# A change to a kernel

A Trainium2 kernel in raw Bass for eight cores. Each change is traced through the code before it is run; then its result is given, and at the end why.

## The inputs

From the reference program:

~~~python
D_MODEL = 2048
BATCH = 4
SEQ = 4096
DEPTH = 1
HEAD_DIM = 128
N_Q_HEADS = 8
N_KV_HEADS = 2
GQA_GROUP = N_Q_HEADS // N_KV_HEADS
ATTN_WIDTH = N_Q_HEADS * HEAD_DIM
KV_WIDTH = N_KV_HEADS * HEAD_DIM
CONV_WIDTH = D_MODEL - ATTN_WIDTH
CONV_GROUPS = 8
MIX_WIDTH = ATTN_WIDTH + CONV_WIDTH
CONV_K = 3
GRID_W = 64
Q_BLOCK = 128
ROPE_THETA = 10000.0
ROPE_AXIS_DIM = HEAD_DIM // 2
EPS = 1e-6
SPLIT_SIZES = (ATTN_WIDTH, KV_WIDTH, KV_WIDTH, ATTN_WIDTH,
               CONV_WIDTH, CONV_WIDTH, CONV_WIDTH, CONV_WIDTH)
IN_PROJ_WIDTH = sum(SPLIT_SIZES)
kernel_name = "hymba_gqa_axialrope_shortconv_block"
def setup_inputs(seed: int = 0) -> dict:
    key = jax.random.key(seed)
    ks = jax.random.split(key, 10)
    f32 = jnp.float32
    x = jax.random.normal(ks[0], (BATCH, SEQ, D_MODEL), f32)
    norm_in = 1.0 + 0.02 * jax.random.normal(ks[1], (DEPTH, D_MODEL), f32)
    w_in = jax.random.normal(ks[2], (DEPTH, D_MODEL, IN_PROJ_WIDTH), f32) * D_MODEL ** -0.5
    q_norm = 1.0 + 0.02 * jax.random.normal(ks[3], (DEPTH, HEAD_DIM), f32)
    k_norm = 1.0 + 0.02 * jax.random.normal(ks[4], (DEPTH, HEAD_DIM), f32)
    conv_w = jax.random.normal(ks[5], (DEPTH, CONV_K, CONV_WIDTH), f32) * CONV_K ** -0.5
    conv_b = 0.02 * jax.random.normal(ks[6], (DEPTH, CONV_WIDTH), f32)
    w_out = jax.random.normal(ks[7], (DEPTH, MIX_WIDTH, D_MODEL), f32) * MIX_WIDTH ** -0.5
    norm_final = 1.0 + 0.02 * jax.random.normal(ks[8], (D_MODEL,), f32)
    return {"x": x, "norm_in": norm_in, "w_in": w_in, "q_norm": q_norm, "k_norm": k_norm,
            "conv_w": conv_w, "conv_b": conv_b, "w_out": w_out, "norm_final": norm_final}
~~~

## The kernel

This version passes the check below. Parts that the changes do not touch are left out, as marked.

~~~python
import contextlib
import numpy as np
import concourse.bass as bass
import concourse.mybir as mybir
from concourse.bass_utils import run_bass_kernel_spmd
F32 = mybir.dt.float32
BF16 = mybir.dt.bfloat16
AF = mybir.ActivationFunctionType
ALU = mybir.AluOpType
AX = mybir.AxisListType
D = 2048
S = 4096
NB = 4
NCORES = 8
NQH = 8
KC = 16
OWN = 2048
NOT = OWN // 128
NKT = S // 128
NFR = NKT + 1
HALO = 0
NPAIR = NKT // 2
NQB = 4
NBLK = NQH * NQB
NST = 16
NSTEP = NBLK * NST
EPS = 1e-6
OFF_Q, OFF_K, OFF_V, OFF_GA, OFF_CB, OFF_CC, OFF_CX, OFF_GC = 0, 1024, 1280, 1536, 2560, 3584, 4608, 5632
SQ128 = float(np.sqrt(128.0))
CC, CX, CB, GC = 0, 1, 2, 3
def last_front(p):
    return 2 * p + 2
N1 = 32
CONV = [(CC, 0), (CX, 0), (CC, 1), (CX, 1), (CB, 0), (GC, 0), (CC, 2), (CX, 2), (CB, 1), (GC, 1),
        (CC, 3), (CX, 3), (CB, 2), (GC, 2), (CB, 3), (GC, 3)]
CONV += [(4 * j + kind, b) for j in range(1, 7) for kind in (CC, CX, CB, GC) for b in range(4)]
CONV += [(28 + kind, b) for kind in (CC, CX) for b in range(4)]
CONV += [(30, 0), (30, 1), (31, 0), (30, 2), (31, 1), (30, 3), (31, 2), (31, 3)]
CONV_AT = {slot: n for n, slot in enumerate(CONV)}
NCONV = len(CONV)
S1_COUNT = {4: 1, 5: 1, 17: 2, 18: 2, 19: 2}
S1_COUNT.update({f: 1 for f in list(range(8, 17)) + list(range(20, NFR))})
S1_FIRST = {f: sum(S1_COUNT.get(i, 0) for i in range(f)) for f in range(-1, NFR)}
S1_HALO = {5: 0, 23: 1}
def s1_slots(f):
    return range(S1_FIRST[f], S1_FIRST[f] + S1_COUNT.get(f, 0))
def w_home(wi):
    return wi % 4 if wi < 8 else wi % 2
def w_load_no(wi):
    return wi // 4 + 1 if wi < 8 else 3 + (wi - 8) // 2
def w_prev(wi):
    return wi - 4 if wi < 10 else wi - 2
NSLOT = [4] * 4 + [3] * 26 + [2, 0]
SLOT0 = [N1 + sum(NSLOT[:k]) for k in range(NBLK + 1)]
NSEG = [NSLOT[k] + (2 if k + 1 < NBLK else 0) for k in range(NBLK)]
SEG0 = [sum(NSEG[:k]) for k in range(NBLK + 1)]
def fill_upto(k, s):
    n = NSEG[k] * 8
    return 0 if s == 0 or n == 0 else 4 + (n - 4) * (s - 1) // (NST - 1)
def after_seg(k, seg):
    return [s for s in range(NST + 1) if fill_upto(k, s) >= 8 * (seg + 1)][0] if seg < NSEG[k] else NST
def seg_bank(k, seg):
    return 6 + (SEG0[k] + seg) % 2
def slot_block(n):
    return [k for k in range(NBLK) if SLOT0[k] <= n < SLOT0[k + 1]][0]
def conv_bank(n):
    if n < N1:
        return 6 + n % 2
    k = slot_block(n)
    i = n - SLOT0[k]
    return seg_bank(k, 1 if i == 0 else i + 2)
HALO_IN = {}
for _n in range(N1, NCONV):
    _k, _wi = slot_block(_n), CONV[_n][0]
    if _n - SLOT0[_k] == 2 and _wi % 4 in (CC, CX) and _wi not in HALO_IN.values():
        HALO_IN[_k] = _wi
def count_before(n, kind):
    return len([1 for wi, b in CONV[:n] if wi % 4 == kind])
def build_program():
    nc = bass.Bass("TRN2", target_bir_lowering=False)
    def din(name, shape, dt=F32):
        return nc.dram_tensor(name, list(shape), dt, kind="ExternalInput").ap()
    x_own = din("x_own", [OWN, D])
    x_oth = din("x_oth", [OWN, D])
    x_halo = din("x_halo", [2, D])
    wkv_d = din("wkv", [4, 128, 2048])
# ... lines 87 to 99 left out
    y = nc.dram_tensor("y", [OWN, D], F32, kind="ExternalOutput").ap()
    def sb(name, shape, dt=F32):
        return nc.alloc_sbuf_tensor(name, list(shape), dt)
    KT = sb("KT", [128, 2, S], BF16)
    V1 = sb("V1", [128, 2, NKT, 130], BF16)
    HN = sb("HN", [128, NQB, KC, 512], BF16)
    HH = sb("HH", [128, KC, 2], BF16)
    MIX = sb("MIX", [128, KC, OWN], BF16)
    PG = sb("PG", [128, 4, 1024], BF16)
    GT = sb("GT", [128, 2, 512], F32)
    OGQ = sb("OGQ", [128, 2, 512], BF16)
    QT0 = sb("QT0", [128, 512], BF16)
    WQA = sb("WQA", [128, 2, 2048], BF16)
    WR = sb("WR", [128, 2, 2048], BF16)
    U = sb("U", [128, OWN + 2], F32)
    QN = sb("QN", [128, 512], F32)
    RA = sb("RA", [128, 2, 256], F32)
    QB = sb("QB", [128, 4, 128], BF16)
    TAB = sb("TAB", [128, 4, 2, 64], F32)
    GQ = sb("GQ", [128, 128], F32)
    JNK = sb("JNK", [128, 2, 128], BF16)
    IDENT = sb("IDENT", [128, 128], BF16)
    SMALL = sb("SMALL", [128, 62], F32)
    PS = nc.alloc_psum_tensor("PS", [128, 8, 512], F32)
    RSC, RS4 = SMALL[:, 0:4], SMALL[:, 4:12]
    RL = SMALL[:, 12:20]
    NEGB, SM, MHALF = SMALL[:, 20:21], SMALL[:, 21:24], SMALL[:, 24:28]
    UHC = SMALL[:, 28:30]
    CONVW, CONVB = SMALL[:, 30:54], SMALL[:, 54:62]
    def flat_f32(view):
        return view.rearrange("p a b -> p (a b)").bitcast(F32)
    XS01 = flat_f32(MIX[:, 0:4, :])
    XS = [XS01[:, 0:2048], XS01[:, 2048:4096], flat_f32(WQA[:, :, :])]
    XH = flat_f32(PG[:, :, :])
    HNB = [MIX[:, 4, :], MIX[:, 5, :]]
    SQJ = MIX[:, 9, :]
    GB = flat_f32(MIX[:, 10:12, :])
    WKV = MIX[:, 12:16, :].rearrange("p a b -> p (a b)").rearrange("p (k c) -> p k c", k=KC)
    HNO = [PG[:, 2 * i:2 * i + 2, :].rearrange("p a b -> p (a b)").rearrange("p (k c) -> p k c", k=KC)
           for i in range(2)]
    QT = [QT0[:, :], OGQ[:, 1, :]]
    OG = OGQ[:, 0, :].rearrange("p (t d) -> p t d", t=4)
    TABK = [OGQ[:, i, :].bitcast(F32).rearrange("p (t c f) -> p t c f", t=2, c=2) for i in range(2)]
    GK = QT0[:, 0:256].bitcast(F32)
    PT = [PG[:, i, :].rearrange("p (a b) -> p a b", a=2) for i in range(3)]
    GATE = [GT[:, 0, :], PG[:, 3, :].bitcast(F32)]
    TC = GT[:, 1, :]
    WQ = WQA[:, 0, :].rearrange("p (k c) -> p k c", k=KC)
    WGA = WQA[:, 1, :].rearrange("p (k c) -> p k c", k=KC)
    WCF = [WR[:, 0, :], WR[:, 1, :], MIX[:, 6, :], MIX[:, 7, :]]
    WC = [w.rearrange("p (k c) -> p k c", k=KC) for w in WCF]
    V0 = V1[:, 0, :, :].rearrange("p a b -> p (a b)")
    WOUT = [KT[:, 0, 0:D], KT[:, 0, D:2 * D], V0[:, 0:D], V0[:, D:2 * D]]
# ... lines 153 to 155 left out
    GFIN = U[:, 0:2048]
    XO = [flat_f32(WR[:, :, :]), flat_f32(WQA[:, :, :]), flat_f32(PG[:, :, :])]
    OSJ = GT[:, :, :].rearrange("p a b -> p (a b)").bitcast(BF16)
    def x_src(f):
        if f == HALO:
            return x_halo[:, :], 2
        if f <= NOT:
            return x_own[(f - 1) * 128:f * 128, :], 128
        t = f - 1 - NOT
        return x_oth[t * 128:(t + 1) * 128, :], 128
    def x_buf(f):
        return XH if f == HALO else XS[(f - 1) % 3]
    def wait_x(eng, f):
        if f == HALO:
            eng.wait_ge(d_xh, 16)
        else:
            eng.wait_ge(d_x[(f - 1) % 3], 16 * ((f - 1) // 3 + 1))
    def rows(f):
        return 2 if f == HALO else 128
    def hn_dst(f, k0):
        if f == HALO:
            return HH[:, k0:k0 + 8, :]
        if f <= NOT:
            o = f - 1
            return HN[:, o // 4, k0:k0 + 8, (o % 4) * 128:(o % 4 + 1) * 128]
        return HNO[f % 2][:, k0:k0 + 8, :]
    def kv_banks(p):
        return 2 * (p % 2)
    with contextlib.ExitStack() as es:
        def sem(name):
            return es.enter_context(nc.semaphore(name))
# ... lines 187 to 193 left out
        d_tabq = sem("d_tabq")
        d_wc = [sem("d_wc%d" % i) for i in range(4)]
        d_wq = sem("d_wq")
        d_wga = sem("d_wga")
# ... lines 198 to 214 left out
        a_sq = sem("act_front_sq")
        a_ht = sem("act_hn")
        a_ssq = sem("act_qk_sq")
        a_v = sem("act_v")
# ... lines 219 to 240 left out
        v_mc = sem("dve_mix_c")
# ... lines 242 to 250 left out
        def wait_conv_read(eng, n):
            wi, b = CONV[n]
            j, kind = divmod(wi, 4)
            eng.wait_ge(conv_read[kind], 4 * j + b + 1)
        def wait_halo_read(eng, wi):
            eng.wait_ge(a_uh if wi % 4 == CC else v_halo, wi // 4 + 1)
        def wait_conv_done(eng, n):
            wi, b = CONV[n]
            j, kind = divmod(wi, 4)
            eng.wait_ge(s_conv[kind], 4 * j + b + 1)
        block = es.enter_context(nc.Block())
        @block.sync
        def _(sp):
            def load_x(f):
                src, n = x_src(f)
                if f >= 4:
                    sp.wait_ge(v_hn, f - 2)
                done = d_xh if f == HALO else d_x[(f - 1) % 3]
                sp.dma_start(out=x_buf(f)[0:n, :], in_=src).then_inc(done, 16)
            def load_tabk(p):
                if p >= 2:
                    sp.wait_ge(v_qb, p - 1)
                sp.dma_start(out=TABK[p % 2], in_=tabk_d[p]).then_inc(d_tabk[p % 2], 16)
            def load_tabq(k):
                qb = k % NQB
                if k > 0:
                    sp.wait_ge(v_qb, NPAIR + k)
                sp.dma_start(out=TAB[:, :, :, :], in_=tabq_d[qb]).then_inc(d_tabq, 16)
            def load_xo(t):
                if t >= 3:
                    sp.wait_ge(d_y[t % 3], 16 * (t // 3))
                sp.dma_start(out=XO[t % 3], in_=x_own[t * 128:(t + 1) * 128, :]).then_inc(d_xo[t % 3], 16)
# ... lines 283 to 289 left out
            for f in range(4, NFR):
# ... lines 291 to 293 left out
                if f == 6:
                    load_tabk(1)
                if f >= 10 and f % 2 == 0:
                    load_tabk((f - 6) // 2)
            load_tabk(NPAIR - 2)
            load_tabk(NPAIR - 1)
            load_tabq(0)
            for k in range(1, NBLK):
                load_tabq(k)
            sp.wait_ge(s_ga, NBLK)
            load_xo(1)
            sp.wait_ge(s_conv[GC], 32)
            load_xo(0)
            sp.wait_ge(v_mc, 32)
            sp.dma_start(out=GFIN, in_=gfin_d).then_inc(d_gfin, 16)
            sp.wait_ge(v_og, NBLK)
            load_xo(2)
            for t in range(NOT - 1):
# ... lines 312 to 320 left out
            for i in range(3):
                sp.wait_ge(d_y[i], 16 * (len(range(i, t, 3)) + (4 if i == t % 3 else 0)))
        @block.tensor
        def _(pe):
            def front_transposes(f):
                n = rows(f)
                pe.wait_ge(v_hn, f + 1)
                if f > 0:
                    pe.wait_ge(a_ht, f)
                    pe.wait_ge(v_ht, f)
                for kc in range(KC):
                    psb = PS[:, 4 + kc // 8, :].bitcast(BF16)
                    ins = pe.transpose(out=psb[:, (kc % 8) * 128:(kc % 8) * 128 + n],
                                       in_=HNB[f % 2][0:n, kc * 128:(kc + 1) * 128], identity=IDENT[0:n, 0:n])
                ins.then_inc(s_tr, 1)
            def kv_project(f):
                t = f - 1
                p = t // 2
                bank = kv_banks(p) + t % 2
                pe.wait_ge(a_ht, f + 1)
                pe.wait_ge(v_ht, f + 1)
                if t % 2 == 0 and p >= 2:
                    pe.wait_ge(v_qn, p - 1)
                    pe.wait_ge(a_v, p - 1)
                for kc in range(KC):
                    if t == 0 and kc % 4 == 0:
                        pe.wait_ge(d_wkv[kc // 4], 16)
                    if t < NOT:
                        lhsT = HN[:, t // 4, kc, (t % 4) * 128:(t % 4 + 1) * 128]
                    else:
                        lhsT = HNO[f % 2][:, kc, :]
                    ins = pe.matmul(out=PS[:, bank, :], lhsT=lhsT, rhs=WKV[:, kc, :],
                                    start=(kc == 0), stop=(kc == KC - 1))
                ins.then_inc(s_kv, 1)
            def k_transposes(p, bank):
                pe.wait_ge(v_qb, p + 1)
                psb = PS[:, bank, :].bitcast(BF16)
                for i in range(4):
                    ins = pe.transpose(out=psb[:, i * 128:(i + 1) * 128], in_=QB[:, i, :], identity=IDENT[:, :])
                ins.then_inc(s_kt, 1)
            def q_transposes(k, bank):
                pe.wait_ge(v_qb, NPAIR + k + 1)
                psb = PS[:, bank, :].bitcast(BF16)
                for i in range(4):
                    ins = pe.transpose(out=psb[:, i * 128:(i + 1) * 128], in_=QB[:, i, :], identity=IDENT[:, :])
                ins.then_inc(s_qt, 1)
            def o_transposes(k, bank):
                pe.wait_ge(v_og, k + 1)
                psb = PS[:, bank, :].bitcast(BF16)
                for i in range(4):
                    ins = pe.transpose(out=psb[:, i * 128:(i + 1) * 128], in_=OG[:, i, :], identity=IDENT[:, :])
                ins.then_inc(s_ot, 1)
            def token_major(w, k, bank, half):
                tt, kh = divmod(half, 2)
                for kc in range(kh * 8, kh * 8 + 8):
                    ins = pe.matmul(out=PS[:, bank, tt * 128:(tt + 1) * 128],
                                    lhsT=HN[:, k % NQB, kc, tt * 128:(tt + 1) * 128], rhs=w[:, kc, :],
                                    start=(kc == 0), stop=(kc == KC - 1))
                return ins
            def q_project(k, bank, half):
                if half == 0:
                    pe.wait_ge(d_wq, 16 * (k // NQB + 1))
                ins = token_major(WQ, k, bank, half)
                if half == 7:
                    ins.then_inc(s_q, 1)
            def gate_project(k, bank, half):
                if half == 0:
                    pe.wait_ge(d_wga, 16 * (k // NQB + 1))
                ins = token_major(WGA, k, bank, half)
                if half == 7:
                    ins.then_inc(s_ga, 1)
            def conv_project(n, kcs):
                wi, b = CONV[n]
                kind = wi % 4
                if kcs[0] == 0:
                    pe.wait_ge(d_wc[w_home(wi)], 16 * w_load_no(wi))
                for kc in kcs:
                    ins = pe.matmul(out=PS[:, conv_bank(n), :], lhsT=WC[w_home(wi)][:, kc, :], rhs=HN[:, b, kc, :],
                                    start=(kc == 0), stop=(kc == KC - 1))
                if kcs[-1] == KC - 1:
                    ins.then_inc(s_conv[kind], 1)
            def conv_halo(wi, bank, col):
                for kc in range(KC):
                    ins = pe.matmul(out=PS[:, bank, col:col + 2], lhsT=WC[w_home(wi)][:, kc, :],
                                    rhs=HH[:, kc, :], start=(kc == 0), stop=(kc == KC - 1))
                ins.then_inc(s_hcc if wi % 4 == CC else s_hcx, 1)
            def scores(e):
                k, s = divmod(e, NST)
                h = k // NQB
                if s == 0:
                    pe.wait_ge(v_qt, k + 1)
                if e >= 2:
                    pe.wait_ge(a_ex, e - 1)
                for i in range(2):
                    kt = 2 * s + i
                    ins = pe.matmul(out=PS[:, 2 * (e % 2) + i, :], lhsT=KT[:, h // 4, kt * 128:(kt + 1) * 128],
                                    rhs=QT[k % 2], start=True, stop=True)
                ins.then_inc(s_qk, 1)
            def values(e):
                k, s = divmod(e, NST)
                h = k // NQB
                pe.wait_ge(a_ex, e + 1)
                if s == 0 and k > 0:
                    pe.wait_ge(v_og, k)
                for i in range(2):
                    kt = 2 * s + i
                    for qt in range(4):
                        ins = pe.matmul(out=PS[:, 4 + qt // 2, (qt % 2) * 256:(qt % 2) * 256 + 129],
                                        lhsT=PT[e % 3][:, i, qt * 128:(qt + 1) * 128], rhs=V1[:, h // 4, kt, 0:129],
                                        start=(kt == 0 and qt % 2 == 0), stop=(kt == NKT - 1), skip_group_check=True)
                ins.then_inc(s_pv, 1)
            def fill(k, seg, half):
                n0 = SLOT0[k]
                bank, other = seg_bank(k, seg), seg_bank(k, seg + 1)
                if seg == 0:
                    if half == 0:
                        wait_conv_read(pe, n0 - 2)
                        if k - 1 in HALO_IN and NSLOT[k - 1] == 3:
                            wait_halo_read(pe, HALO_IN[k - 1])
                    if half == 6 and k > 0:
                        wait_conv_read(pe, n0 - 1)
                        o_transposes(k - 1, other)
                    q_project(k + 1, bank, half)
                elif seg == 1:
                    if half == 0:
                        if k > 0:
                            pe.wait_ge(v_ma, k)
                        else:
                            wait_conv_read(pe, n0 - 1)
                    conv_project(n0, range(2 * half, 2 * half + 2))
                elif seg == 2:
                    if half == 0:
                        pe.wait_ge(v_qn, NPAIR + k + 2)
                    gate_project(k + 1, bank, half)
                elif seg == 3:
                    if half == 0:
                        wait_conv_read(pe, n0)
                    if half == 4:
                        pe.wait_ge(v_gate, k + 2)
                        q_transposes(k + 1, other)
                    conv_project(n0 + 1, range(2 * half, 2 * half + 2))
                elif seg == 4:
                    if half == 0:
                        pe.wait_ge(v_qt, k + 2)
                    if half == 4 and k in HALO_IN:
                        wait_conv_read(pe, n0 + 1)
                        conv_halo(HALO_IN[k], other, 0)
                    conv_project(n0 + 2, range(2 * half, 2 * half + 2))
                else:
                    if half == 0:
                        wait_conv_read(pe, n0 + 1)
                        if k in HALO_IN:
                            wait_halo_read(pe, HALO_IN[k])
                    conv_project(n0 + 3, range(2 * half, 2 * half + 2))
            pe.wait_ge(d_id, 16)
            front_transposes(0)
            for f in range(NFR):
                if f + 1 < NFR:
                    if f - 1 in S1_HALO:
                        pe.wait_ge(v_halo, S1_HALO[f - 1] + 1)
                    if f >= 6 and f % 2 == 0:
                        pe.wait_ge(a_kt, (f - 6) // 2 + 1)
                    front_transposes(f + 1)
                if f > 0:
                    kv_project(f)
                if f >= 5 and f % 2 == 1:
                    pe.wait_ge(v_ht, min(f + 2, NFR))
                    k_transposes((f - 5) // 2, 5)
                for n in s1_slots(f):
                    if n >= 2:
                        wait_conv_read(pe, n - 2)
                    conv_project(n, range(KC))
                if f in S1_HALO:
                    pe.wait_ge(a_ht, f + 2)
                    conv_halo(4 * S1_HALO[f] + CC, 4, 0)
                    conv_halo(4 * S1_HALO[f] + CX, 4, 2)
            for half in range(8):
                q_project(0, 4, half)
            pe.wait_ge(a_kt, NPAIR - 2)
            k_transposes(NPAIR - 2, 5)
            wait_conv_read(pe, N1 - 4)
            conv_project(N1 - 2, range(KC))
            pe.wait_ge(v_qn, NPAIR - 1)
            pe.wait_ge(a_v, NPAIR - 1)
            for half in range(8):
                gate_project(0, 1, half)
            pe.wait_ge(a_kt, NPAIR - 1)
            k_transposes(NPAIR - 1, 5)
            wait_conv_read(pe, N1 - 3)
            conv_project(N1 - 1, range(KC))
            pe.wait_ge(v_qn, NPAIR + 1)
            q_transposes(0, 4)
            pe.wait_ge(v_gate, 1)
            scores(0)
            for k in range(NBLK):
                for s in range(NST):
                    e = k * NST + s
                    if e == 0:
                        pe.wait_ge(v_qn, NPAIR)
                        pe.wait_ge(a_v, NPAIR)
                    if e + 1 < NSTEP:
                        scores(e + 1)
                    for hq in range(fill_upto(k, s), fill_upto(k, s + 1)):
                        fill(k, *divmod(hq, 8))
                    if k == NBLK - 1 and s == 2:
                        wait_conv_read(pe, NCONV - 2)
                        o_transposes(k - 1, seg_bank(k, 0))
                    values(e)
            for t in range(NOT):
                if t == 0:
                    pe.wait_ge(a_ex, NSTEP)
                    pe.wait_ge(v_mc, 32)
                elif t == 1:
                    pe.wait_ge(v_og, NBLK)
                    pe.wait_ge(v_ma, NBLK)
                else:
                    pe.wait_ge(v_oa, t - 1)
                pe.wait_ge(v_ma, NBLK - NQB + t // 4 + 1)
                for db in range(4):
                    for ec in range(KC):
                        if t == 0 and db == 0 and ec % 4 == 0:
                            pe.wait_ge(d_wo[ec // 4], 64)
                        ins = pe.matmul(out=PS[:, 4 * (t % 2) + db, :], lhsT=MIX[:, ec, t * 128:(t + 1) * 128],
                                        rhs=WOUT[ec][:, db * 512:(db + 1) * 512],
                                        start=(ec == 0), stop=(ec == KC - 1))
                    if t == NOT - 1 and db < 3:
                        ins.then_inc(s_op, 1)
                    if t == 0 and db == 1:
                        pe.wait_ge(v_ma, NBLK - 1)
                        o_transposes(NBLK - 1, 7)
                ins.then_inc(s_op, 1)
        @block.scalar
        def _(act):
            def front_square(f):
                n = rows(f)
                wait_x(act, f)
                if f > 0:
                    act.wait_ge(a_sq, f)
                if f >= 4:
                    act.wait_ge(v_hn, f - 3)
                act.activation(out=SQJ[0:n, :], in_=x_buf(f)[0:n, :], func=AF.Square,
                               accum_out=RSC[0:n, f % 4:f % 4 + 1]).then_inc(a_sq, 1)
            def front_copy(f):
                n = rows(f)
                act.wait_ge(s_tr, f + 1)
                src = PS[:, 4, :].bitcast(BF16).rearrange("p (a b) -> p a b", a=8)[:, :, 0:n]
                act.copy(out=hn_dst(f, 0), in_=src).then_inc(a_ht, 1)
            def row_squares(n, src):
                for i in range(4):
                    c = 4 * n + i
                    if c >= 2:
                        act.wait_ge(a_ssq, c - 1)
                    if i == 0 and n >= 2:
                        act.wait_ge(v_qn, n - 1)
                    col = (n % 2) * 4 + i
                    act.activation(out=JNK[:, c % 2, :], in_=src(i), func=AF.Square,
                                   accum_out=RS4[:, col:col + 1]).then_inc(a_ssq, 1)
            def k_squares(p):
                b = kv_banks(p)
                act.wait_ge(s_kv, 2 * p + 2)
                row_squares(p, lambda i: PS[:, b + i % 2, (i // 2) * 128:(i // 2 + 1) * 128])
            def q_squares(k, bank):
                act.wait_ge(s_q, k + 1)
                row_squares(NPAIR + k, lambda i: PS[:, bank, i * 128:(i + 1) * 128])
            def v_copy(p):
                b = kv_banks(p)
                act.wait_ge(s_kv, 2 * p + 2)
                src = PS[:, b:b + 2, 256:512].rearrange("p t (h d) -> p h t d", h=2)
                act.copy(out=V1[:, :, 2 * p:2 * p + 2, 0:128], in_=src).then_inc(a_v, 1)
            def kt_copy(p, bank):
                act.wait_ge(s_kt, p + 1)
                src = PS[:, bank, :].bitcast(BF16)[:, 0:512].rearrange("p (h c) -> p h c", h=2)
                act.copy(out=KT[:, :, p * 256:(p + 1) * 256], in_=src).then_inc(a_kt, 1)
            def conv_evict(n):
                wi, b = CONV[n]
                j, kind = divmod(wi, 4)
                bank = conv_bank(n)
                if kind == CC:
                    act.wait_ge(s_conv[CC], 4 * j + b + 1)
                    if j > 0:
                        act.wait_ge(v_mc, 4 * (j - 1) + min(b + 2, 4))
                    act.copy(out=U[:, 1 + b * 512:1 + (b + 1) * 512], in_=PS[:, bank, :]).then_inc(a_cc, 1)
                elif kind == GC:
                    act.wait_ge(s_conv[GC], 4 * j + b + 1)
                    act.wait_ge(v_cb, count_before(n, CB))
                    if count_before(n, GC) > 0:
                        act.wait_ge(v_mc, count_before(n, GC))
                    act.activation(out=TC, in_=PS[:, bank, :], func=AF.Tanh, scale=0.5).then_inc(a_tg, 1)
            def halo_evict(j, bank):
                act.wait_ge(s_hcc, j + 1)
                if j < 2:
                    act.wait_ge(s_hcx, j + 1)
                if j > 0:
                    act.wait_ge(v_halo, j)
                act.copy(out=UHC, in_=PS[:, bank, 0:2]).then_inc(a_uh, 1)
            def gate_tanh(k, bank):
                act.wait_ge(s_ga, k + 1)
                if k >= 2:
                    act.wait_ge(v_og, k - 1)
                act.activation(out=GATE[k % 2], in_=PS[:, bank, :], func=AF.Tanh, scale=0.5).then_inc(a_tga, 1)
            for f in range(3):
                front_square(f)
            front_copy(0)
            for f in range(NFR):
                for n in s1_slots(f - 1):
                    conv_evict(n)
                if f - 1 in S1_HALO:
                    halo_evict(S1_HALO[f - 1], 4)
                if f + 1 < NFR:
                    front_copy(f + 1)
                if f >= 3 and f % 2 == 1:
                    v_copy((f - 3) // 2)
                    k_squares((f - 3) // 2)
                if f + 3 < NFR:
                    front_square(f + 3)
                if f >= 5 and f % 2 == 1:
                    kt_copy((f - 5) // 2, 5)
            v_copy(NPAIR - 1)
            k_squares(NPAIR - 1)
            conv_evict(N1 - 3)
            q_squares(0, 4)
            kt_copy(NPAIR - 2, 5)
            conv_evict(N1 - 2)
            gate_tanh(0, 1)
            kt_copy(NPAIR - 1, 5)
            conv_evict(N1 - 1)
            act.wait_ge(v_const, 1)
            for k in range(NBLK):
                n0 = SLOT0[k]
                for s in range(NST):
                    e = k * NST + s
                    act.wait_ge(s_qk, e + 1)
                    if e >= 3:
                        act.wait_ge(s_pv, e - 2)
                    act.activation(out=PT[e % 3], in_=PS[:, 2 * (e % 2):2 * (e % 2) + 2, :], func=AF.Exp,
                                   bias=NEGB, scale=1.0).then_inc(a_ex, 1)
                    if s == 0 and k > 0:
                        conv_evict(n0 - 1)
                    if s == after_seg(k, 0) and k + 1 < NBLK:
                        q_squares(k + 1, seg_bank(k, 0))
                    if s == after_seg(k, 1) and k + 1 < NBLK:
                        conv_evict(n0)
                    if s == after_seg(k, 2) and k + 1 < NBLK:
                        gate_tanh(k + 1, seg_bank(k, 2))
                    if s == after_seg(k, 3) and NSLOT[k] >= 3:
                        conv_evict(n0 + 1)
                    if s == min(after_seg(k, 3) + 2, 15) and k in HALO_IN and HALO_IN[k] % 4 == CC:
                        halo_evict(HALO_IN[k] // 4, seg_bank(k, 3))
                    if s == after_seg(k, 4) and NSLOT[k] == 4:
                        conv_evict(n0 + 2)
            for t in range(NOT - 1):
                act.wait_ge(v_oa, t + 1)
                if t > 0:
                    act.wait_ge(a_osq, t)
                if t >= 4:
                    act.wait_ge(v_yo, t - 3)
# ... lines 677 to 684 left out
        def _(dve):
            chain = [0]
            def ch(ins):
                ins.then_inc(v_ch, 1)
                chain[0] += 1
            def ch_wait():
                dve.wait_ge(v_ch, chain[0])
            def front_ms(f):
                n = rows(f)
                dve.wait_ge(a_sq, f + 1)
                dve.tensor_scalar(out=RSC[0:n, f % 4:f % 4 + 1], in0=RSC[0:n, f % 4:f % 4 + 1], scalar1=1.0 / D,
                                  scalar2=EPS, op0=ALU.mult, op1=ALU.add).then_inc(v_ms, 1)
            def front_scale(f):
                n = rows(f)
                dve.wait_ge(p_pow, f + 1)
                if f >= 2:
                    dve.wait_ge(s_tr, f - 1)
                if f == 0:
                    dve.wait_ge(d_gb, 16)
                dve.scalar_tensor_tensor(out=HNB[f % 2][0:n, :], in0=x_buf(f)[0:n, :],
                                         scalar=RSC[0:n, f % 4:f % 4 + 1], in1=GB[0:n, :],
                                         op0=ALU.mult, op1=ALU.mult).then_inc(v_hn, 1)
            def front_copy(f):
                n = rows(f)
                dve.wait_ge(s_tr, f + 1)
                src = PS[:, 5, :].bitcast(BF16).rearrange("p (a b) -> p a b", a=8)[:, :, 0:n]
                dve.tensor_copy(out=hn_dst(f, 8), in_=src).then_inc(v_ht, 1)
            def qk_ms(n):
                dve.wait_ge(a_ssq, 4 * n + 4)
                c = (n % 2) * 4
                dve.tensor_scalar(out=RS4[:, c:c + 4], in0=RS4[:, c:c + 4], scalar1=1.0 / 128, scalar2=EPS,
                                  op0=ALU.mult, op1=ALU.add).then_inc(v_qms, 1)
            def qk_norm(n, src, gain):
                dve.wait_ge(p_qpow, n + 1)
                for i in range(4):
                    c = (n % 2) * 4 + i
                    ins = dve.scalar_tensor_tensor(out=QN[:, i * 128:(i + 1) * 128], in0=src(i),
                                                   scalar=RS4[:, c:c + 1], in1=gain, op0=ALU.mult, op1=ALU.mult)
                ins.then_inc(v_qn, 1)
            def rope(n, x1, x2, ct, st, ta, tb, o1, o2):
                dve.wait_ge(v_qn, n + 1)
                dve.tensor_tensor(out=ta, in0=x2, in1=st, op=ALU.mult)
                dve.tensor_tensor(out=tb, in0=x1, in1=st, op=ALU.mult)
                ch(dve.tensor_tensor(out=x1, in0=x1, in1=ct, op=ALU.mult))
                ch(dve.tensor_tensor(out=x2, in0=x2, in1=ct, op=ALU.mult))
                dve.wait_ge(v_ch, chain[0] - 1)
                dve.tensor_tensor(out=o1, in0=x1, in1=ta, op=ALU.subtract)
                ch_wait()
                dve.tensor_tensor(out=o2, in0=x2, in1=tb, op=ALU.add).then_inc(v_qb, 1)
            def k_post(p):
# ... lines 735 to 739 left out
                X = QN[:, :].rearrange("p (h t s f) -> p h t s f", h=2, t=2, s=2)
                T = TABK[p % 2]
                ct = T[:, :, 0, :].unsqueeze(1).to_broadcast([128, 2, 2, 64])
                st = T[:, :, 1, :].unsqueeze(1).to_broadcast([128, 2, 2, 64])
                A = RA[:, 0, :].rearrange("p (h t f) -> p h t f", h=2, t=2)
                B = RA[:, 1, :].rearrange("p (h t f) -> p h t f", h=2, t=2)
                O = QB[:, :, :].rearrange("p (h t) (s f) -> p h t s f", h=2, s=2)
                rope(p, X[:, :, :, 0, :], X[:, :, :, 1, :], ct, st, A, B, O[:, :, :, 0, :], O[:, :, :, 1, :])
            def q_post(k, bank):
                n = NPAIR + k
                qk_norm(n, lambda i: PS[:, bank, i * 128:(i + 1) * 128], GQ[:, :])
                dve.wait_ge(d_tabq, 16 * (k + 1))
                if k == 0:
                    dve.wait_ge(s_kt, NPAIR)
                else:
                    dve.wait_ge(s_qt, k)
                X = QN[:, :].rearrange("p (t s f) -> p t s f", t=4, s=2)
                A = RA[:, 0, :].rearrange("p (t f) -> p t f", t=4)
                B = RA[:, 1, :].rearrange("p (t f) -> p t f", t=4)
                O = QB[:, :, :].rearrange("p t (s f) -> p t s f", s=2)
                rope(n, X[:, :, 0, :], X[:, :, 1, :], TAB[:, :, 0, :], TAB[:, :, 1, :], A, B,
                     O[:, :, 0, :], O[:, :, 1, :])
            def qt_copy(k, bank):
                dve.wait_ge(s_qt, k + 1)
                dve.tensor_copy(out=QT[k % 2], in_=PS[:, bank, :].bitcast(BF16)[:, 0:512]).then_inc(v_qt, 1)
            def gate(k, bank):
                dve.wait_ge(a_tga, k + 1)
                dve.scalar_tensor_tensor(out=GATE[k % 2], in0=GATE[k % 2], scalar=1.0, in1=PS[:, bank, :],
                                         op0=ALU.add, op1=ALU.mult).then_inc(v_gate, 1)
            def normalise(k):
                dve.wait_ge(s_pv, (k + 1) * NST)
                c = (k % 2) * 4
                sums = PS[:, 4:6, :].rearrange("p a (b c) -> p a b c", b=2)[:, :, :, 128]
                ch(dve.reciprocal(out=RL[:, c:c + 4].rearrange("p (a b) -> p a b", a=2), in_=sums))
                ch_wait()
                dve.wait_ge(v_gate, k + 1)
                if k > 0:
                    dve.wait_ge(s_ot, k)
                for qt in range(4):
                    o = PS[:, 4 + qt // 2, (qt % 2) * 256:(qt % 2) * 256 + 128]
                    ins = dve.scalar_tensor_tensor(out=OG[:, qt, :], in0=o, scalar=RL[:, c + qt:c + qt + 1],
                                                   in1=GATE[k % 2][:, qt * 128:(qt + 1) * 128],
                                                   op0=ALU.mult, op1=ALU.mult)
                ins.then_inc(v_og, 1)
            def ot_copy(k, bank):
                h, qb = divmod(k, NQB)
                dve.wait_ge(s_ot, k + 1)
                dve.tensor_copy(out=MIX[:, h, qb * 512:(qb + 1) * 512],
                                in_=PS[:, bank, :].bitcast(BF16)[:, 0:512]).then_inc(v_ma, 1)
            taps_at = {}
            def conv_taps(n):
                wi, b = CONV[n]
                j = wi // 4
                u0 = 1 + b * 512
                dve.wait_ge(v_cx, 4 * j + min(b + 2, 4))
                dve.wait_ge(v_halo, j + 1)
                if count_before(n, CB) > 0:
                    dve.wait_ge(v_cb, count_before(n, CB))
                if count_before(n, GC) > 0:
                    dve.wait_ge(v_mc, count_before(n, GC))
                ch(dve.tensor_scalar(out=TC, in0=U[:, u0:u0 + 512], scalar1=CONVW[:, 3 * j + 1:3 * j + 2],
                                     scalar2=CONVB[:, j:j + 1], op0=ALU.mult, op1=ALU.add))
                ch_wait()
                ch(dve.scalar_tensor_tensor(out=TC, in0=U[:, u0 - 1:u0 + 511], scalar=CONVW[:, 3 * j:3 * j + 1],
                                            in1=TC, op0=ALU.mult, op1=ALU.add))
                ch_wait()
                ch(dve.scalar_tensor_tensor(out=TC, in0=U[:, u0 + 1:u0 + 513],
                                            scalar=CONVW[:, 3 * j + 2:3 * j + 3], in1=TC,
                                            op0=ALU.mult, op1=ALU.add))
                taps_at[n] = chain[0]
            def conv_evict(n, taps_done=False):
                wi, b = CONV[n]
                j, kind = divmod(wi, 4)
                c = 4 * j + b
                bank = conv_bank(n)
                u0 = 1 + b * 512
                zb = U[:, u0 - 1:u0 + 511]
                if kind == CX:
                    dve.wait_ge(a_cc, c + 1)
                    dve.wait_ge(s_conv[CX], c + 1)
                    dve.tensor_tensor(out=U[:, u0:u0 + 512], in0=PS[:, bank, :], in1=U[:, u0:u0 + 512],
                                      op=ALU.mult).then_inc(v_cx, 1)
                elif kind == CB:
                    if not taps_done:
                        conv_taps(n)
                    dve.wait_ge(v_ch, taps_at[n])
                    dve.wait_ge(s_conv[CB], c + 1)
                    dve.tensor_tensor(out=U[:, u0 - 1:u0 + 511], in0=PS[:, bank, :], in1=TC,
                                      op=ALU.mult).then_inc(v_cb, 1)
                elif kind == GC:
                    dve.wait_ge(a_tg, c + 1)
                    dve.scalar_tensor_tensor(out=TC, in0=TC, scalar=1.0, in1=PS[:, bank, :],
                                             op0=ALU.add, op1=ALU.mult).then_inc(v_sg, 1)
                    dve.wait_ge(v_sg, c + 1)
                    dve.wait_ge(v_cb, c + 1)
                    dve.scalar_tensor_tensor(out=MIX[:, 8 + j, b * 512:(b + 1) * 512], in0=zb, scalar=0.5, in1=TC,
                                             op0=ALU.mult, op1=ALU.mult).then_inc(v_mc, 1)
            def halo_evict(j, bank, col):
                dve.wait_ge(a_uh, j + 1)
                dve.wait_ge(s_hcx, j + 1)
                dve.tensor_tensor(out=U[:, 0:1], in0=PS[:, bank, col:col + 1], in1=UHC[:, 0:1], op=ALU.mult)
                dve.tensor_tensor(out=U[:, OWN + 1:OWN + 2], in0=PS[:, bank, col + 1:col + 2], in1=UHC[:, 1:2],
                                  op=ALU.mult).then_inc(v_halo, 1)
            front_ms(0)
            front_ms(1)
            front_scale(0)
            front_scale(1)
            front_copy(0)
            for f in range(NFR):
                if f + 2 < NFR:
                    front_ms(f + 2)
                for n in s1_slots(f - 1):
                    conv_evict(n)
                if f - 1 in S1_HALO:
                    halo_evict(S1_HALO[f - 1], 4, 2)
                if f + 1 < NFR:
                    front_copy(f + 1)
                if f + 2 < NFR:
                    front_scale(f + 2)
                if f == 2:
                    dve.wait_ge(d_const, 64)
                    ch(dve.reduce_max(out=SM[:, 0:1], in_=GQ[:, :], axis=AX.X, apply_absolute_value=True))
                    ch(dve.reduce_max(out=SM[:, 1:2], in_=GK, axis=AX.X, apply_absolute_value=True))
                    ch_wait()
                    ch(dve.tensor_tensor(out=SM[:, 2:3], in0=SM[:, 0:1], in1=SM[:, 1:2], op=ALU.mult))
                    ch_wait()
                    ch(dve.tensor_scalar(out=NEGB, in0=SM[:, 2:3], scalar1=-SQ128, scalar2=None, op0=ALU.mult))
                    ch_wait()
                    dve.tensor_scalar(out=GQ[:, :], in0=GQ[:, :], scalar1=1.0 / SQ128, scalar2=None,
                                      op0=ALU.mult).then_inc(v_const, 1)
                    dve.wait_ge(v_const, 1)
                if f >= 3 and f % 2 == 1:
                    qk_ms((f - 3) // 2)
                if f >= 4 and f % 2 == 0:
                    k_post((f - 4) // 2)
            qk_ms(NPAIR - 1)
            conv_evict(N1 - 3)
            k_post(NPAIR - 1)
            qk_ms(NPAIR)
            conv_evict(N1 - 2)
            gate(0, 1)
            q_post(0, 4)
            conv_evict(N1 - 1)
            qt_copy(0, 4)
            for k in range(NBLK):
                n0 = SLOT0[k]
                if k > 0:
                    early = CONV[n0 - 1][0] % 4 == CB
                    if early:
                        conv_taps(n0 - 1)
                    normalise(k - 1)
                    conv_evict(n0 - 1, early)
                    ot_copy(k - 1, seg_bank(k, 0 if k == NBLK - 1 else 1))
                if k + 1 < NBLK:
                    qk_ms(NPAIR + k + 1)
                    q_post(k + 1, seg_bank(k, 0))
                    conv_evict(n0)
                    gate(k + 1, seg_bank(k, 2))
                    qt_copy(k + 1, seg_bank(k, 2))
                    if NSLOT[k] >= 3:
                        conv_evict(n0 + 1)
                    if k in HALO_IN and HALO_IN[k] % 4 == CX:
                        halo_evict(HALO_IN[k] // 4, seg_bank(k, 3), 0)
                    if NSLOT[k] == 4:
                        conv_evict(n0 + 2)
            normalise(NBLK - 1)
            ot_copy(NBLK - 1, 7)
            dve.wait_ge(d_gfin, 16)
            for t in range(NOT - 1):
                xo = XO[t % 3]
                c = t % 4
                dve.wait_ge(d_xo[t % 3], 16 * (t // 3 + 1))
                dve.wait_ge(s_op, t + 1)
                dve.tensor_tensor(out=xo, in0=PS[:, 4 * (t % 2):4 * (t % 2) + 4, :].rearrange("p a b -> p (a b)"),
                                  in1=xo, op=ALU.add).then_inc(v_oa, 1)
                dve.wait_ge(a_osq, t + 1)
                dve.tensor_scalar(out=RSC[:, c:c + 1], in0=RSC[:, c:c + 1], scalar1=1.0 / D, scalar2=EPS,
                                  op0=ALU.mult, op1=ALU.add).then_inc(v_oms, 1)
                dve.wait_ge(p_opow, t + 1)
                dve.wait_ge(v_oa, t + 1)
                dve.scalar_tensor_tensor(out=xo, in0=xo, scalar=RSC[:, c:c + 1], in1=GFIN,
# ... lines 921 to 947 left out
        def _(pool):
            def front_pow(f):
                n = rows(f)
                pool.wait_ge(v_ms, f + 1)
                r = RSC[0:n, f % 4:f % 4 + 1]
                pool.tensor_tensor(out=r, in0=r, in1=MHALF[0:n, 0:1], op=ALU.pow).then_inc(p_pow, 1)
            def qk_pow(n):
                pool.wait_ge(v_qms, n + 1)
                r = RS4[:, (n % 2) * 4:(n % 2) * 4 + 4]
                pool.tensor_tensor(out=r, in0=r, in1=MHALF, op=ALU.pow).then_inc(p_qpow, 1)
            def load_conv(wi):
                if wi >= 4:
                    wo = w_prev(wi)
                    wait_conv_done(pool, CONV_AT[(wo, 3)])
                    if wo % 4 == CC:
                        pool.wait_ge(s_hcc, wo // 4 + 1)
                    if wo % 4 == CX:
                        pool.wait_ge(s_hcx, wo // 4 + 1)
                pool.dma_start(out=WCF[w_home(wi)], in_=wcv_d[wi]).then_inc(d_wc[w_home(wi)], 16)
            pool.dma_start(out=IDENT[:, :], in_=ident_d).then_inc(d_id, 16)
            for c in range(4):
# ... lines 969 to 975 left out
            for f in range(NFR):
                if f + 2 < NFR:
                    front_pow(f + 2)
                if f >= 3 and f % 2 == 1:
                    qk_pow((f - 3) // 2)
                if f == 2:
# ... lines 982 to 1004 left out
            qk_pow(NPAIR)
            for k in range(NBLK):
                if k + 1 < NBLK:
                    qk_pow(NPAIR + k + 1)
                for wi in range(10, 32):
                    if k == (slot_block(CONV_AT[(wi - 2, 3)]) + 1 if CONV_AT[(wi - 2, 3)] >= N1 else 0):
                        load_conv(wi)
                h = k // NQB
                if k % NQB == 2 and h + 1 < NQH:
                    pool.wait_ge(s_q, k + 2)
                    pool.dma_start(out=WQA[:, 0, :], in_=wq_d[h + 1]).then_inc(d_wq, 16)
                    pool.wait_ge(s_ga, k + 2)
                    pool.dma_start(out=WQA[:, 1, :], in_=wga_d[h + 1]).then_inc(d_wga, 16)
                if k == 17:
                    pool.wait_ge(s_pv, 16 * NST)
                    for i in range(4):
                        pool.dma_start(out=WOUT[i], in_=wout_d[i]).then_inc(d_wo[0], 16)
                for r in {NBLK - 3: (0,), NBLK - 2: (1, 2)}.get(k, ()):
                    pool.wait_ge(s_ga, NBLK - NQB + r + 1)
                    wait_conv_done(pool, CONV_AT[(31, r)])
                    for i in range(4):
                        pool.dma_start(out=WOUT[4 * (r + 1) + i], in_=wout_d[4 * (r + 1) + i]).then_inc(d_wo[r + 1], 16)
            for t in range(NOT):
                pool.wait_ge(v_oms, t + 1)
                r = RSC[:, t % 4:t % 4 + 1] if t < NOT - 1 else RL[:, 7:8]
                pool.tensor_tensor(out=r, in0=r, in1=MHALF[:, 0:1], op=ALU.pow).then_inc(p_opow, 1)
    return nc
def _rope_tables():
    grid_w = 64
    nrows = S // grid_w
    row = np.repeat(np.arange(nrows, dtype=np.float32), grid_w)
    col = np.tile(np.arange(grid_w, dtype=np.float32), nrows)
    inv_freq = (np.float32(10000.0) ** (-(np.arange(0, 64, 2, dtype=np.float32)) / np.float32(64.0))).astype(np.float32)
    ang_r = (row[:, None] * inv_freq[None, :]).astype(np.float32)
    ang_c = (col[:, None] * inv_freq[None, :]).astype(np.float32)
    tab = np.zeros((S, 2, 64), dtype=np.float32)
    tab[:, 0, 0:32] = np.cos(ang_r)
    tab[:, 0, 32:64] = np.cos(ang_c)
    tab[:, 1, 0:32] = np.sin(ang_r)
    tab[:, 1, 32:64] = np.sin(ang_c)
    return tab
def _chunked(w):
    return w.reshape(KC, 128, w.shape[1]).transpose(1, 0, 2)
_NC_CACHE = {}
def kernel(x, norm_in, w_in, q_norm, k_norm, conv_w, conv_b, w_out, norm_final):
# ... lines 1050 to 1102 left out
~~~

## The check

Each version is built for the chip and then run in the instruction-level simulator with its race detector on. The run must end, and the outputs must be finite and agree with the reference within bounds. A version can fail by a data race, a semaphore race, a deadlock, NaN or inf, wrong values, a read of memory that it has not written, or a refusal by the build. The simulator fills memory that was never written with NaN and refuses most reads of bytes that still belong to an earlier tile. The race detector takes semaphore waits and drains, with what follows from them, as order. Queue order serves between TensorE's matmuls and transposes, except in the row-tile case below; on another engine it does not order a compute instruction's write after an earlier compute instruction's read, whatever the distance. It also counts as data races, when nothing orders them, two engines on one PSUM bank and 32-partition quadrant, reads included; two matmuls from different row tiles of one tiling mode into one bank and quadrant; and two Pool instructions in which different Q7 cores both read or both write the same 16 partitions, the cores being counted from each operand's start partition. A wait on an engine's compute instruction covers its earlier compute instructions. Most reads of SBUF or PSUM bytes last written under another tensor's name are refused, padding included.

## Change 1, to the kernel above

~~~diff
--- before.py
+++ after.py
@@ -35,7 +35,7 @@
         (CC, 3), (CX, 3), (CB, 2), (GC, 2), (CB, 3), (GC, 3)]
 CONV += [(4 * j + kind, b) for j in range(1, 7) for kind in (CC, CX, CB, GC) for b in range(4)]
 CONV += [(28 + kind, b) for kind in (CC, CX) for b in range(4)]
-CONV += [(30, 0), (30, 1), (31, 0), (30, 2), (31, 1), (30, 3), (31, 2), (31, 3)]
+CONV += [(30, 0), (30, 1), (30, 2), (31, 0), (31, 1), (31, 2), (30, 3), (31, 3)]
 CONV_AT = {slot: n for n, slot in enumerate(CONV)}
 NCONV = len(CONV)
 S1_COUNT = {4: 1, 5: 1, 17: 2, 18: 2, 19: 2}
@@ -50,13 +50,15 @@
     return wi // 4 + 1 if wi < 8 else 3 + (wi - 8) // 2
 def w_prev(wi):
     return wi - 4 if wi < 10 else wi - 2
-NSLOT = [4] * 4 + [3] * 26 + [2, 0]
+NSLOT = [4] * 3 + [3] * 27 + [2, 1]
 SLOT0 = [N1 + sum(NSLOT[:k]) for k in range(NBLK + 1)]
 NSEG = [NSLOT[k] + (2 if k + 1 < NBLK else 0) for k in range(NBLK)]
 SEG0 = [sum(NSEG[:k]) for k in range(NBLK + 1)]
 def fill_upto(k, s):
     n = NSEG[k] * 8
-    return 0 if s == 0 or n == 0 else 4 + (n - 4) * (s - 1) // (NST - 1)
+    if k == NBLK - 1:
+        return 0 if s == 0 else min(n, 2 + s)
+    return 0 if s == 0 else 4 + (n - 4) * (s - 1) // (NST - 1)
 def after_seg(k, seg):
     return [s for s in range(NST + 1) if fill_upto(k, s) >= 8 * (seg + 1)][0] if seg < NSEG[k] else NST
 def seg_bank(k, seg):
@@ -68,6 +70,8 @@
         return 6 + n % 2
     k = slot_block(n)
     i = n - SLOT0[k]
+    if k == NBLK - 1:
+        return seg_bank(k, 0)
     return seg_bank(k, 1 if i == 0 else i + 2)
 HALO_IN = {}
 for _n in range(N1, NCONV):
@@ -432,7 +436,14 @@
             def fill(k, seg, half):
                 n0 = SLOT0[k]
                 bank, other = seg_bank(k, seg), seg_bank(k, seg + 1)
-                if seg == 0:
+                if k == NBLK - 1:
+                    if half == 0:
+                        wait_conv_read(pe, n0 - 2)
+                    if half == 6:
+                        wait_conv_read(pe, n0 - 1)
+                        o_transposes(k - 1, other)
+                    conv_project(n0, range(2 * half, 2 * half + 2))
+                elif seg == 0:
                     if half == 0:
                         wait_conv_read(pe, n0 - 2)
                         if k - 1 in HALO_IN and NSLOT[k - 1] == 3:
@@ -486,14 +497,15 @@
                 if f >= 5 and f % 2 == 1:
                     pe.wait_ge(v_ht, min(f + 2, NFR))
                     k_transposes((f - 5) // 2, 5)
+                if f in S1_HALO:
+                    pe.wait_ge(a_ht, f + 2)
+                    for wi, col in ((4 * S1_HALO[f] + CC, 0), (4 * S1_HALO[f] + CX, 2)):
+                        pe.wait_ge(d_wc[w_home(wi)], 16 * w_load_no(wi))
+                        conv_halo(wi, 4, col)
                 for n in s1_slots(f):
                     if n >= 2:
                         wait_conv_read(pe, n - 2)
                     conv_project(n, range(KC))
-                if f in S1_HALO:
-                    pe.wait_ge(a_ht, f + 2)
-                    conv_halo(4 * S1_HALO[f] + CC, 4, 0)
-                    conv_halo(4 * S1_HALO[f] + CX, 4, 2)
             for half in range(8):
                 q_project(0, 4, half)
             pe.wait_ge(a_kt, NPAIR - 2)
@@ -522,14 +534,10 @@
                         scores(e + 1)
                     for hq in range(fill_upto(k, s), fill_upto(k, s + 1)):
                         fill(k, *divmod(hq, 8))
-                    if k == NBLK - 1 and s == 2:
-                        wait_conv_read(pe, NCONV - 2)
-                        o_transposes(k - 1, seg_bank(k, 0))
                     values(e)
             for t in range(NOT):
                 if t == 0:
                     pe.wait_ge(a_ex, NSTEP)
-                    pe.wait_ge(v_mc, 32)
                 elif t == 1:
                     pe.wait_ge(v_og, NBLK)
                     pe.wait_ge(v_ma, NBLK)
@@ -547,6 +555,7 @@
                         ins.then_inc(s_op, 1)
                     if t == 0 and db == 1:
                         pe.wait_ge(v_ma, NBLK - 1)
+                        pe.wait_ge(v_mc, 32)
                         o_transposes(NBLK - 1, 7)
                 ins.then_inc(s_op, 1)
         @block.scalar
@@ -622,10 +631,10 @@
                 front_square(f)
             front_copy(0)
             for f in range(NFR):
+                if f - 1 in S1_HALO:
+                    halo_evict(S1_HALO[f - 1], 4)
                 for n in s1_slots(f - 1):
                     conv_evict(n)
-                if f - 1 in S1_HALO:
-                    halo_evict(S1_HALO[f - 1], 4)
                 if f + 1 < NFR:
                     front_copy(f + 1)
                 if f >= 3 and f % 2 == 1:
@@ -658,7 +667,7 @@
                         conv_evict(n0 - 1)
                     if s == after_seg(k, 0) and k + 1 < NBLK:
                         q_squares(k + 1, seg_bank(k, 0))
-                    if s == after_seg(k, 1) and k + 1 < NBLK:
+                    if s == after_seg(k, 0 if k == NBLK - 1 else 1):
                         conv_evict(n0)
                     if s == after_seg(k, 2) and k + 1 < NBLK:
                         gate_tanh(k + 1, seg_bank(k, 2))
@@ -848,10 +857,10 @@
             for f in range(NFR):
                 if f + 2 < NFR:
                     front_ms(f + 2)
+                if f - 1 in S1_HALO:
+                    halo_evict(S1_HALO[f - 1], 4, 2)
                 for n in s1_slots(f - 1):
                     conv_evict(n)
-                if f - 1 in S1_HALO:
-                    halo_evict(S1_HALO[f - 1], 4, 2)
                 if f + 1 < NFR:
                     front_copy(f + 1)
                 if f + 2 < NFR:
@@ -889,7 +898,7 @@
                         conv_taps(n0 - 1)
                     normalise(k - 1)
                     conv_evict(n0 - 1, early)
-                    ot_copy(k - 1, seg_bank(k, 0 if k == NBLK - 1 else 1))
+                    ot_copy(k - 1, seg_bank(k, 1))
                 if k + 1 < NBLK:
                     qk_ms(NPAIR + k + 1)
                     q_post(k + 1, seg_bank(k, 0))
@@ -902,6 +911,8 @@
                         halo_evict(HALO_IN[k] // 4, seg_bank(k, 3), 0)
                     if NSLOT[k] == 4:
                         conv_evict(n0 + 2)
+                else:
+                    conv_evict(n0)
             normalise(NBLK - 1)
             ot_copy(NBLK - 1, 7)
             dve.wait_ge(d_gfin, 16)
~~~

### Trace

**Step 1. The hunks in order.**
- CONV tail: slots 120–127 become (30,0),(30,1),(30,2),(31,0),(31,1),(31,2),(30,3),(31,3). This moves TC, U and MIX[:,15].
- NSLOT: `[4]*3+[3]*27+[2,1]`. This shifts SLOT0, SEG0, banks 6/7, HALO_IN and the load_conv blocks.
- fill_upto: a special ramp for block 31. conv_bank: slot 127 takes seg_bank(31,0).
- fill: a branch for k=31 with conv 127 and o_transposes(30).
- PE phase 1: halos move ahead of the slots and gain d_wc waits (bank 4).
- PE main loop: the s==2 o_transposes is removed. Tail: `v_mc,32` moves from t=0's start to db==1.
- ACT and DVE: the phase-1 halo_evict goes first, slot 127 is evicted in block 31, and ot_copy always uses seg_bank(k,1).

**Step 2. Counts.** 12+81+2+1 = 96 and N1+96 = 128 = NCONV. SLOT0 is 32,36,40,44,47,…, with SLOT0[29]=122, SLOT0[30]=125, SLOT0[31]=127. NSEG is 6 three times, 5 for blocks 3–29, then 4 and 1. SEG0[3]=18, SEG0[30]=153, SEG0[31]=157. Banks: seg(30,0..4) = 7,6,7,6,7; seg(31,0)=7, seg(31,1)=6. Slots 125 and 126 are in bank 6 and slot 127 is in bank 7.

**Step 3. Does each bank have its previous reader waited for?** Block 3: seg 0 is bank 6, last used by slot 42 (seg 16), and `wait_conv_read(pe, n0 - 2)` names 42; half 6 waits for 43 in bank 7. Block 4: seg 23 is bank 7, last used by slot 45 (seg 21), n0-2=45; half 6 waits for 46. Block 30: n0-2=123 and n0-1=124 match likewise. Slot 126 reuses slot 125's bank 6, and seg 3 half 0 waits for `n0`=125.

**Step 4. Bank 7 in block 31.** Its last contents are q_transposes(31), written in block 30 seg 3 (other = seg_bank(30,4)=7). The n0-2 wait is for slot 125, which DVE evicts before qt_copy(31), so it does not cover that read. The covering wait is in scores: `pe.wait_ge(v_qt, k + 1)`, with k=31. It is issued at step 15 of block 30 as scores(e+1), before any fill of block 31, so qt_copy(31) has finished.

**Step 5. Bank 6 in block 31.** Half 6 waits for conv_read of 126 (CB, b3) before o_transposes(30,6). ot_copy(30) now reads seg_bank(31,1)=6, the same bank. The conv_read table is left out; by kind and count its CB threshold is 28+3+1=32.

**Step 6. Can block 31 stall?** fill_upto is 0,3,4,5,6,7,8 for s=0..6, so half 6 runs at s=4 and half 7 at s=5. Half 6 needs v_cb 32 and v_og 31. DVE at k=31 runs conv_taps(126), normalise(30), conv_evict(126), ot_copy(30). normalise(30) needs s_pv 496, complete at block 30's end, and s_ot 30, posted in block 30 seg 0. None of this needs later PE work. after_seg(31,0)=6, so ACT evicts slot 127 after exp s=6; its scores precede half 7, and half 7 needs no later ACT instruction. DVE's new `conv_evict(n0)` precedes normalise(31), which needs s_ot 31 from half 6. The chain advances.

**Step 7. TC and U under the new tail.** GC 123 waits v_cb 31 (slot 122 read TC); 124 waits v_mc 29; 125 waits v_cb 31 and v_mc 30. Taps of 126 wait v_mc 31, so GC 125's TC read is done. GC 127 waits v_cb 32 and v_mc 31. zb of block b covers U[512b:512b+512], while taps of b+1 begin at U[512(b+1)], so CB0, CB1, CB2 in a row destroy nothing still to be read. Each CB write waits `v_ch, taps_at[n]`, and GC waits v_cb c+1 before reading zb.

**Step 8. Shifted halos.** First i=2 slots: 34,38 (j=2); 49,52; 64,70; 82,85; 97,100; 112,118 (j=7). All twelve channels for j=2..7 appear, each CX halo before its CB slots (52 before 56, 118 before 120). The CC halo lands at seg 4 half 4, step 14 of a 40-half block, and ACT reads it at min(13+2,15)=15. Bank `other` held slot n0+1, which is waited for; the next block's seg 0 waits wait_halo_read when NSLOT is 3, and seg 5 does when it is 4. U[:,0] and U[:,2049] are rewritten after the previous j's taps and GC reads, which DVE's own v_ch and v_sg waits already cover.

**Step 9. Weight loads.** Can a PE slot wait for a load that Pool issues too late? wi's first slot is five after (wi-2,3) in the regular part, and no block has five slots. wi=30: slot 115 is block 26, load at k=27, first use 120 in block 28. wi=31: slot 119 is block 28, load at k=29, first use 123 in block 29 seg 3. Pool first runs qk_pow for block 30's queries, which needs only q_project in seg 0, so it reaches the load while PE waits at seg 3 at worst.

**Step 10. WOUT over old inputs.** Rows r=0..2 wait `CONV_AT[(31, r)]`: slots 123, 124, 125. (30,r) at 120, 121, 122 precedes each on PE, where matmuls complete in program order by the Trainium skill's TensorE page. The destination line is left out, but the gating still follows every printed conv read of columns r. XO[0] waits s_conv[GC] 32, the last slot, after 126.

**Step 11. Phase-1 halos.** At f=5 the halo uses wi 0 and 1; at f=23, wi 4 and 5. The new waits are d_wc[0],d_wc[1] ≥16 and ≥32. The later loads wi 8 and 9 need s_hcc and s_hcx of 2, so those weights cannot be overwritten early. Slot 1 and slot 20 needed the same `d_wc[1]` loads in the same trip, and slot 0 at f=4 and slot 16 at f=19 had already waited for the `d_wc[0]` loads, so no new dependency arises. Bank 4 is free after `a_ht, f + 2`. ACT waits both s_hcc and s_hcx, DVE waits a_uh, and front transposes of the next trip wait v_halo. On both engines halo_evict still precedes front_copy(f+1), so PE's wait cannot cycle.

**Step 12. The removed v_mc wait at t=0.** t=0 reads MIX[:,15,0:128], written by GC b0 (v_mc 29). PE already waited in block 31 for v_cb 32, whose instruction on DVE follows the writes for b0..b2, and a wait covers earlier instructions. v_ma 29 covers head 7. Banks 0–3 are clear by a_ex. DVE may still write MIX columns 1536 onward and read bank 7 then; both are disjoint. Before o_transposes(31,7), v_mc 32 covers slot 127's bank reads, and later t inherit it for b3. At t=1, v_ma 32 frees banks 6 and 7.

**Step 13. Forecast.** No access remained unordered and no cycle was found. The riskiest new access is conv 127 into bank 7, closed by the v_qt 32 wait in scores; the next is t=0's read of MIX[:,15], closed by the v_cb wait at half 6. The version is expected to pass, with the left-out conv_read table and phase-1 load lines as the residual doubt.

Verdict before the run: it passes the check (chance of passing: 88 in 100).

### Result

The version passed the check.

## Why change 1 passed

A near version failed with a data race:

~~~text
RaceCondition: Single-core race (core 0)
READ(WR) without proper synchronization with prior op WRITE(WR) that updates d_wc1 to 16, but this READ only waited on d_wc1 >= 0. The prior op is SDMA packets on SWDGE queue 0 (qPoolDynamic) engines 0,1,2,3,4,5,6,7,8,9,10,11,12,13,14,15 (#6 on engine 0).
Prior Instruction I-21183 :  PL DMACopy out=[dt.bfloat16@WR_set+2048:[[4096, 128], [1, 2048]]] in=[dt.float32@wcv_set+262144:[[2048, 128], [1, 2048]]] queue=qPoolDynamic mode=Copy oob_is_err=True cce_op=AluOpType.bypass single_packet=False ant_dge_precooked=False  update:S[d_wc1]+=16
[cut]
~~~

From that version to this one:

~~~diff
--- before.py
+++ after.py
@@ -500,6 +500,7 @@
                 if f in S1_HALO:
                     pe.wait_ge(a_ht, f + 2)
-                    conv_halo(4 * S1_HALO[f] + CC, 4, 0)
-                    conv_halo(4 * S1_HALO[f] + CX, 4, 2)
+                    for wi, col in ((4 * S1_HALO[f] + CC, 0), (4 * S1_HALO[f] + CX, 2)):
+                        pe.wait_ge(d_wc[w_home(wi)], 16 * w_load_no(wi))
+                        conv_halo(wi, 4, col)
                 for n in s1_slots(f):
                     if n >= 2:
@@ -631,8 +632,8 @@
             front_copy(0)
             for f in range(NFR):
+                if f - 1 in S1_HALO:
+                    halo_evict(S1_HALO[f - 1], 4)
                 for n in s1_slots(f - 1):
                     conv_evict(n)
-                if f - 1 in S1_HALO:
-                    halo_evict(S1_HALO[f - 1], 4)
                 if f + 1 < NFR:
                     front_copy(f + 1)
@@ -857,8 +858,8 @@
                 if f + 2 < NFR:
                     front_ms(f + 2)
+                if f - 1 in S1_HALO:
+                    halo_evict(S1_HALO[f - 1], 4, 2)
                 for n in s1_slots(f - 1):
                     conv_evict(n)
-                if f - 1 in S1_HALO:
-                    halo_evict(S1_HALO[f - 1], 4, 2)
                 if f + 1 < NFR:
                     front_copy(f + 1)
~~~

The easiest place to break was the hoisted halo matmuls. `conv_halo` contains no weight wait of its own; only `conv_project` waits on `d_wc`, at `kcs[0] == 0`. In the kernel before the change, trip f=5 ran slot 1 = (CX, 0) first. Its wait for d_wc1 at 16 therefore preceded the halo's read of WC[1].

Once the halo comes ahead of the slots, that protection arrives too late. The near version showed it: "READ(WR)" had "only waited on d_wc1 >= 0", against the Pool DMA into WR_set+2048, which is WR[:, 1, :], the home of wi 1. Likely the reader is the CX halo matmul; the reading instruction is cut from the message. The CC halo was already safe, because slot 0 at f=4 had waited for d_wc0.

The passing version closes this with `pe.wait_ge(d_wc[w_home(wi)], 16 * w_load_no(wi))`: 16 for wi 0 and 1, 32 for wi 4 and 5. At f=23, slot 20 = (5, 0) is likewise the first CX slot of its channel, so the unprotected form would likely race there too (not run).

The deciding rule is in the message and in the Trainium skill's DMA page: landed data is known from the completion semaphore, once its full count has been waited for.

On a chip. No chip run of this version is shown, and a pass in the simulator leaves that open.

The trace in hindsight. The forecast was right. Step 11 decided it: it set down the new waits "≥16 and ≥32" and checked them against the later loads of wi 8 and 9. It did not say that `conv_halo` has no weight wait of its own, and step 13 ranked conv 127 in bank 7 and t=0's MIX read as the riskiest accesses instead.

Recounted: slots 122, 125, 127; banks 7 and 6; block 31's ramp 0,3,4,5,6,7,8; the twelve halo slots from 34 to 118.

Steps 5 and 12 rested on the left-out `conv_read` table, and step 10 on a left-out WOUT line. The pass settles the doubts of step 13 in the simulator only.

To carry over. When a matmul that carries no wait of its own is moved ahead of a neighbour on its queue, check which of the neighbour's semaphore waits it had inherited for its weights, and that each is issued before it in the new place.
